# A change to a kernel

A Trainium2 kernel in Tile for eight cores. Each change is traced through the code before it is run; then its result is given, and at the end why.

## The reference

~~~python
import math
import jax, jax.numpy as jnp
from jax import lax
import numpy as np
D_MODEL = 1024
BATCH = 1
SEQ = 512
DEPTH = 1
H_A = 8
DQK_A = D_MODEL // 16
DV_A = D_MODEL // 8
QK_A = H_A * DQK_A
V_A = H_A * DV_A
CHUNK = 64
CONV_K = 4
H_B = 8
HD_B = D_MODEL // 8
W_B = H_B * HD_B
QBLK = 128
D_FF = 4 * D_MODEL
EPS = 1e-6
IN_SIZES = (QK_A, QK_A, V_A, V_A, H_A, H_A, W_B, W_B, W_B, D_MODEL, D_MODEL)
IN_COLS = sum(IN_SIZES)
kernel_name = "hybrid_mlstm_stickbreaking_block"
def rms_norm(x, g):
    xf = x.astype(jnp.float32)
    y = xf * lax.rsqrt(jnp.mean(xf * xf, axis=-1, keepdims=True) + EPS)
    return (y * g.astype(jnp.float32)).astype(x.dtype)
def head_rms_norm(x, g):
    xf = x.astype(jnp.float32)
    y = xf * lax.rsqrt(jnp.mean(xf * xf, axis=-1, keepdims=True) + EPS)
    return y * g.astype(jnp.float32)
def causal_conv(x, w):
    S = x.shape[1]
    xp = jnp.pad(x, ((0, 0), (CONV_K - 1, 0), (0, 0)))
    y = xp[:, 0:S] * w[0]
    for j in range(1, CONV_K):
        y = y + xp[:, j:j + S] * w[j]
    return y
def mlstm_chunkwise(q, k, v, i_pre, f_pre):
    B, S, H, _ = q.shape
    NC = S // CHUNK
    to_chunks = lambda a: jnp.moveaxis(a.astype(jnp.float32).reshape(B, NC, CHUNK, H, -1), 3, 1)
    q = to_chunks(q)
    k = to_chunks(k) * (DQK_A ** -0.5)
    v = to_chunks(v)
    gate = lambda a: jnp.moveaxis(a.astype(jnp.float32).reshape(B, NC, CHUNK, H), 3, 1)
    logf = jax.nn.log_sigmoid(gate(f_pre))
    ig = gate(i_pre)
    b = jnp.cumsum(logf, axis=-1)
    b_last = b[..., -1]
    a = b_last[..., None] - b + ig
    m_loc = jnp.max(a, axis=-1)
    w = jnp.exp(a - m_loc[..., None])
    S_loc = jnp.einsum('bhcs,bhcsk,bhcsv->bhckv', w, k, v)
    n_loc = jnp.einsum('bhcs,bhcsk->bhck', w, k)
    def step(carry, inp):
        S_prev, n_prev, m_prev = carry
        S_l, n_l, m_l, bl = inp
        m_new = jnp.maximum(bl + m_prev, m_l)
        sp = jnp.exp(bl + m_prev - m_new)
        sl = jnp.exp(m_l - m_new)
        S_new = sp[..., None, None] * S_prev + sl[..., None, None] * S_l
        n_new = sp[..., None] * n_prev + sl[..., None] * n_l
        return (S_new, n_new, m_new), (S_prev, n_prev, m_prev)
    init = (jnp.zeros_like(S_loc[:, :, 0]), jnp.zeros_like(n_loc[:, :, 0]), jnp.zeros_like(m_loc[:, :, 0]))
    xs = (jnp.moveaxis(S_loc, 2, 0), jnp.moveaxis(n_loc, 2, 0), jnp.moveaxis(m_loc, 2, 0), jnp.moveaxis(b_last, 2, 0))
    _, (S0, n0, m0) = lax.scan(step, init, xs)
    S0 = jnp.moveaxis(S0, 0, 2)
    n0 = jnp.moveaxis(n0, 0, 2)
    m0 = jnp.moveaxis(m0, 0, 2)
    causal = jnp.tril(jnp.ones((CHUNK, CHUNK), dtype=bool))
    D = jnp.where(causal, b[..., :, None] - b[..., None, :] + ig[..., None, :], -jnp.inf)
    b_inter = b + m0[..., None]
    m_t = jnp.maximum(b_inter, jnp.max(D, axis=-1))
    P = jnp.exp(D - m_t[..., None]) * jnp.einsum('bhctk,bhcsk->bhcts', q, k)
    inter = jnp.exp(b_inter - m_t)
    num = jnp.einsum('bhcts,bhcsv->bhctv', P, v) + inter[..., None] * jnp.einsum('bhctk,bhckv->bhctv', q, S0)
    den = jnp.sum(P, axis=-1) + inter * jnp.einsum('bhctk,bhck->bhct', q, n0)
    h = num / jnp.maximum(jnp.abs(den), jnp.exp(-m_t))[..., None]
    return jnp.moveaxis(h, 1, 3).reshape(B, S, H, DV_A)
def stick_breaking(q, k, v):
    S = q.shape[1]
    scale = HD_B ** -0.5
    outs = []
    for blk in range(S // QBLK):
        t0, t1 = blk * QBLK, (blk + 1) * QBLK
        z = jnp.einsum('bqhd,bshd->bhqs', q[:, t0:t1], k[:, :t1]) * scale
        t_idx = t0 + jnp.arange(QBLK)
        s_idx = jnp.arange(t1)
        strict = s_idx[None, :] < t_idx[:, None]
        log_keep = jnp.where(strict, jax.nn.log_sigmoid(-z), 0.0)
        suffix = lax.cumsum(log_keep, axis=3, reverse=True) - log_keep
        A = jnp.where(strict, jnp.exp(jax.nn.log_sigmoid(z) + suffix), 0.0)
        outs.append(jnp.einsum('bhqs,bshd->bqhd', A, v[:, :t1]))
    return jnp.concatenate(outs, axis=1)
def setup_float32(seed: int = 0) -> dict:
    key = jax.random.key(0)
    ks = jax.random.split(key, 15)
    n = jax.random.normal
    f32 = jnp.float32
    x = n(ks[0], (BATCH, SEQ, D_MODEL), f32)
    norm_mix_g = 1.0 + 0.1 * n(ks[1], (DEPTH, D_MODEL), f32)
    w_in = n(ks[2], (DEPTH, D_MODEL, IN_COLS), f32) * D_MODEL ** -0.5
    b_if = jnp.concatenate([0.5 * n(ks[3], (DEPTH, H_A), f32),
                            3.0 + 0.5 * n(ks[4], (DEPTH, H_A), f32)], axis=-1)
    b_gate = 0.02 * n(ks[5], (DEPTH, 2 * D_MODEL), f32)
    conv_w = n(ks[6], (DEPTH, CONV_K, 2 * QK_A), f32) * CONV_K ** -0.5
    mlstm_norm_g = 1.0 + 0.1 * n(ks[7], (DEPTH, V_A), f32)
    sb_q_norm_g = 1.0 + 0.1 * n(ks[8], (DEPTH, HD_B), f32)
    sb_k_norm_g = 1.0 + 0.1 * n(ks[9], (DEPTH, HD_B), f32)
    w_out = n(ks[10], (DEPTH, D_MODEL, D_MODEL), f32) * D_MODEL ** -0.5
    norm_mlp_g = 1.0 + 0.1 * n(ks[11], (DEPTH, D_MODEL), f32)
    w_up = n(ks[12], (DEPTH, D_MODEL, D_FF), f32) * D_MODEL ** -0.5
    w_down = n(ks[13], (DEPTH, D_FF, D_MODEL), f32) * D_FF ** -0.5
    return {"x": x, "norm_mix_g": norm_mix_g, "w_in": w_in, "b_if": b_if, "b_gate": b_gate,
            "conv_w": conv_w, "mlstm_norm_g": mlstm_norm_g, "sb_q_norm_g": sb_q_norm_g,
            "sb_k_norm_g": sb_k_norm_g, "w_out": w_out, "norm_mlp_g": norm_mlp_g,
            "w_up": w_up, "w_down": w_down}
def reference_float32(x, norm_mix_g, w_in, b_if, b_gate, conv_w, mlstm_norm_g, sb_q_norm_g, sb_k_norm_g,
              w_out, norm_mlp_g, w_up, w_down):
    B, S, _ = x.shape
    split_idx = np.cumsum(IN_SIZES)[:-1].tolist()
    for l in range(DEPTH):
        h = rms_norm(x, norm_mix_g[l])
        p = h @ w_in[l]
        q_a, k_a, v_a, o_a, i_a, f_a, q_b, k_b, v_b, g_a, g_b = jnp.split(p, split_idx, axis=-1)
        qk_a = jax.nn.silu(causal_conv(jnp.concatenate([q_a, k_a], axis=-1), conv_w[l]))
        q_a, k_a = qk_a[..., :QK_A], qk_a[..., QK_A:]
        i_pre = i_a.astype(jnp.float32) + b_if[l, :H_A].astype(jnp.float32)
        f_pre = f_a.astype(jnp.float32) + b_if[l, H_A:].astype(jnp.float32)
        h_a = mlstm_chunkwise(q_a.reshape(B, S, H_A, DQK_A), k_a.reshape(B, S, H_A, DQK_A),
                              v_a.reshape(B, S, H_A, DV_A), i_pre, f_pre)
        h_a = head_rms_norm(h_a, mlstm_norm_g[l].reshape(H_A, DV_A)).reshape(B, S, V_A)
        y_a = jax.nn.sigmoid(o_a.astype(jnp.float32)) * h_a
        qn = head_rms_norm(q_b.reshape(B, S, H_B, HD_B), sb_q_norm_g[l])
        kn = head_rms_norm(k_b.reshape(B, S, H_B, HD_B), sb_k_norm_g[l])
        y_b = stick_breaking(qn, kn, v_b.reshape(B, S, H_B, HD_B).astype(jnp.float32)).reshape(B, S, W_B)
        gates = jax.nn.sigmoid(jnp.concatenate([g_a, g_b], axis=-1).astype(jnp.float32)
                               + b_gate[l].astype(jnp.float32))
        y = gates[..., :D_MODEL] * y_a + gates[..., D_MODEL:] * y_b
        x = x + y.astype(x.dtype) @ w_out[l]
        h2 = rms_norm(x, norm_mlp_g[l])
        x = x + jnp.square(jax.nn.relu(h2 @ w_up[l])) @ w_down[l]
    return x
_drawn_inputs = setup_float32
def setup_float32(seed=0):
    import zlib
    import numpy as np
    out = dict(_drawn_inputs(seed))
    spreads = {}
    factors = {'b_gate': 8.0, 'sb_q_norm_g': 3.372, 'sb_k_norm_g': 3.151}
    for name, (base, spread) in spreads.items():
        noise = np.random.default_rng([zlib.crc32(name.encode()), seed]).standard_normal(out[name].shape)
        drawn = base * np.exp(spread * noise) if base else spread * noise
        out[name] = __import__('jax').numpy.asarray(drawn.astype(out[name].dtype))
    for name, factor in factors.items():
        out[name] = (out[name] * factor).astype(out[name].dtype)
    return out
def setup_inputs():
    return {k: jnp.asarray(v).astype(jnp.bfloat16) for k, v in setup_float32(0).items()}
def reference(**inputs):
    out = reference_float32(**{k: v.astype(jnp.float32) for k, v in inputs.items()})
    return jax.tree.map(lambda v: v.astype(jnp.bfloat16), out)
~~~

## The kernel

This version passes the check below.

~~~python
import math
from contextlib import ExitStack
from concourse import bass, mybir
from concourse.replica_groups import get_hbm_peer
BF = mybir.dt.bfloat16
F32 = mybir.dt.float32
AF = mybir.ActivationFunctionType
OP = mybir.AluOpType
GROUPS = [list(range(8))]
ET = mybir.EngineType
AX = ("core_a", "core_b", "hbm")
EPS = 1e-6
BIG = 1.0e30
def input_shard_spec():
    return {
        "mlstm_norm_g": (None, AX),
        "norm_mlp_g": (None, "hbm"),
        "w_out": (None, None, "hbm"),
        "w_up": (None, None, "hbm"),
        "w_down": (None, None, "hbm"),
    }
def bc(ap, shape):
    return ap.to_broadcast(shape)
def kernel(tc, ins, outs):
    nc = tc.nc
    PE, ACT, DVE, GP, SP = nc.tensor, nc.scalar, nc.vector, nc.gpsimd, nc.sync
    x_d = ins["x"][0]
    w_in = ins["w_in"][0].rearrange("(k p) c -> p k c", p=128)
    out = outs[0][0]
    pid = SP.partition_id()
    gpid = GP.partition_id()
    with (
        tc.sbuf_pool(name="sb", bufs=1) as sb,
        tc.psum_pool(name="ps", bufs=1) as psp,
        ExitStack() as stack,
    ):
        def S(shape, dt, name, tag=None):
            return sb.tile(shape, dt, name=name, tag=tag or name)
        def P(shape, name, b):
            return psp.tile(shape, F32, name=name, tag="b%d" % b, bufs=1)
        x_sb = S([128, 4, 1024], BF, "x_sb")
        for i in range(4):
            SP.dma_start(out=x_sb[:, i, :], in_=x_d[i * 128:(i + 1) * 128, :])
        vrow1 = S([8, 128], BF, "vrow1")
        ACT.dma_start(out=vrow1[:], in_=ins["norm_mix_g"][0].rearrange("(k p) -> k p", p=128))
        vrowA = S([2, 128], BF, "vrowA")
        vrowB = S([5, 128], BF, "vrowB")
        vrowC = S([6, 128], BF, "vrowC")
        bif = S([128, 2], BF, "bif")
        SP.dma_start(out=vrowA[0:1, :], in_=ins["sb_q_norm_g"][:, :])
        SP.dma_start(out=vrowA[1:2, :], in_=ins["sb_k_norm_g"][:, :])
        wtok = S([128, 8, 514], BF, "wtok")
        wfe = S([128, 8, 512], BF, "wfe")
        w16 = S([128, 8, 16], BF, "w16")
        def wload(dst, off):
            SP.dma_start(out=dst, in_=w_in[:, :, bass.ds(pid * 128 + off, 128)])
        wload(wtok[:, :, 256:384], 3088)
        SP.dma_start(out=w16[:], in_=w_in[:, :, 3072:3088])
        wload(wtok[:, :, 384:512], 4112)
        SP.dma_start(out=wfe[:, :, 0:64], in_=w_in[:, :, bass.ds(pid * 64, 64)])
        SP.dma_start(out=wfe[:, :, 64:128], in_=w_in[:, :, bass.ds(pid * 64 + 512, 64)])
        SP.dma_start(out=vrowB[0:4, :], in_=ins["norm_mlp_g"][0].rearrange("(k p) -> k p", p=128))
        SP.dma_start(out=vrowB[4:5, :], in_=ins["mlstm_norm_g"][:, :])
        wload(wtok[:, :, 0:128], 1024)
        wload(wtok[:, :, 128:256], 5136)
        wload(wfe[:, :, 128:256], 2048)
        wload(wfe[:, :, 256:384], 6160)
        wload(wfe[:, :, 384:512], 7184)
        half = nc.s_assert_within(pid & 1, 0, 1)
        other = nc.s_assert_within((pid + 1) & 1, 0, 1)
        wout = S([128, 8, 512], BF, "wout")
        wo_v = ins["w_out"][0].rearrange("(k p) c -> p k c", p=128)
        for k in range(0, 8, 4):
            SP.dma_start(out=wout[:, k:k + 4], in_=wo_v[:, k:k + 4])
        wup = S([128, 8, 2048], BF, "wup")
        wu_v = ins["w_up"][0].rearrange("(s k p) c -> p s k c", s=2, p=128)
        wdn = S([128, 32, 512], BF, "wdn")
        wd_v = ins["w_down"][0].rearrange("(s k p) c -> p s k c", s=2, p=128)
        def load_half(dst, src, side, a, n):
            SP.dma_start(out=dst, in_=src[:, bass.ds(side, 1), a:a + n].rearrange("p s k c -> p (s k) c"))
        for k in range(4):
            load_half(wup[:, k:k + 1], wu_v, half, k, 1)
        for k in range(4):
            load_half(wup[:, 4 + k:5 + k], wu_v, other, k, 1)
        man = tc.manual_schedule(engines={ET.PE, ET.Activation, ET.DVE, ET.Pool, ET.SP})
        stack.enter_context(man)
        ones_b = S([128, 128], BF, "ones_b")
        DVE.memset(ones_b[:], 1.0)
        negh = S([128, 8], F32, "negh")
        DVE.memset(negh[:], -0.5)
        warm = S([128, 512], BF, "warm")
        DVE.memset(warm[:], 0.0)
        zer = S([128, 512], F32, "zer")
        DVE.memset(zer[:], 0.0)
        ones_f = S([128, 128], F32, "ones_f")
        DVE.memset(ones_f[:], 1.0)
        negones = S([128, 128], BF, "negones")
        DVE.memset(negones[:], -1.0)
        vaug = S([128, 4, 129], BF, "vaug")
        DVE.memset(vaug[:, :, 128:129], 1.0)
        qkp = S([128, 515], BF, "qkp")
        DVE.memset(qkp[:, 0:3], 0.0)
        ident = S([128, 128], BF, "ident")
        GP.affine_select(out=ident[:], in_=ones_b[:], pattern=[[-1, 128]], compare_op=OP.is_equal, fill=0.0, base=0, channel_multiplier=1)
        GP.dma_start(out=bif[:], in_=ins["b_if"][:, :].rearrange("o (t h) -> o t h", t=2)[:, :, bass.ds(gpid, 1)].rearrange("o t h -> o (t h)").to_broadcast([128, 2]))
        GP.dma_start(out=vrowC[2:6, 0:64], in_=ins["conv_w"][0][:, bass.ds(gpid * 64, 64)])
        GP.dma_start(out=vrowC[2:6, 64:128], in_=ins["conv_w"][0][:, bass.ds(gpid * 64 + 512, 64)])
        GP.dma_start(out=vrowC[0:2, :], in_=ins["b_gate"][0].rearrange("(t c) -> t c", t=2)[:, bass.ds(gpid * 128, 128)])
        yrecv = S([128, 8, 128], BF, "yrecv")
        junk = S([128, 1024], BF, "junk")
        junk2 = S([128, 128], BF, "junk2")
        ACT.activation(out=junk2[:, 0:8], in_=negh[:], func=AF.Softplus)
        def warmup(n, b, cols=512):
            wp = P([128, 512], "warm_ps", b)
            for _ in range(n):
                PE.matmul(wp[:, 0:cols], lhsT=warm[:, 0:128], rhs=warm[:, 0:cols], start=True, stop=True)
        warmup(4, 5)
        vp1 = P([128, 8], "vp1", 5)
        PE.matmul(vp1[:], lhsT=vrow1[:], rhs=ident[0:8, 0:8], start=True, stop=True)
        vc1 = S([128, 8], F32, "vc1")
        hT = S([128, 8, 512], BF, "hT")
        ss = S([128, 4], F32, "ss")
        rx = S([128, 4], F32, "rx")
        vb = S([128, 4, 128], BF, "vb")
        qkn = S([128, 4, 2, 128], BF, "qkn")
        gts = S([128, 4, 2], F32, "gts")
        ssq = S([128, 2, 4], F32, "ssq")
        rq = S([128, 2, 4], F32, "rq")
        qkT = S([128, 2, 512], BF, "qkT")
        gqk = S([128, 2], F32, "gqk")
        vc = S([128, 24], F32, "vc")
        tmx = S([128, 4], F32, "tmx")
        epst = S([128, 4], F32, "epst")
        rxb16 = S([128, 4], BF, "rxb16")
        rxb = S([128, 512], BF, "rxb")
        hN = S([128, 8, 512], BF, "hN")
        u_f = S([128, 128], F32, "u_f")
        ident_f = S([128, 128], F32, "ident_f")
        neg_l = S([128, 128], BF, "neg_l")
        negm = S([128, 128], BF, "negm")
        mbig = S([128, 128], F32, "mbig")
        x_own = S([128, 512], BF, "x_own")
        pqs = [P([128, 258], "pq", 2 + i) for i in range(4)]
        tps = {}
        def sumsq(i):
            ACT.activation(out=junk[:], in_=x_sb[:, i, :], func=AF.Square, scale=1.0 / 32, accum_out=ss[:, i:i + 1])
            GP.tensor_scalar(tmx[:, i:i + 1], ss[:, i:i + 1], EPS, None, op0=OP.add)
            GP.tensor_tensor(rx[:, i:i + 1], tmx[:, i:i + 1], negh[:, 0:1], op=OP.pow)
        def xtrans(i):
            for hf in range(2):
                tp = P([128, 4, 128], "tp", hf + 6 * (i % 2))
                tps[i, hf] = tp
                for kk in range(4):
                    k = hf * 4 + kk
                    PE.matmul(tp[:, kk, :], lhsT=x_sb[:, i, k * 128:(k + 1) * 128], rhs=ident[:], start=True, stop=True)
        def xevac(i, hf):
            tp = tps[i, hf]
            dst = hT[:, hf * 4:hf * 4 + 4, i * 128:(i + 1) * 128]
            if hf == 0 or i < 3:
                DVE.tensor_tensor(dst, tp[:], bc(vc1[:, hf * 4:hf * 4 + 4].unsqueeze(2), [128, 4, 128]), op=OP.mult)
            else:
                for kk in range(4):
                    ACT.activation(out=hT[:, 4 + kk, i * 128:(i + 1) * 128], in_=tp[:, kk, :], func=AF.Copy, scale=vc1[:, 4 + kk:5 + kk])
        def proj(i, t):
            ts = slice(i * 128, (i + 1) * 128)
            sl = slice(0, 128) if t == 0 else slice(128, 258)
            for k in range(8):
                PE.matmul(pqs[i][:, sl], lhsT=hT[:, k, ts], rhs=wtok[:, k, 256 + sl.start:256 + sl.stop], start=(k == 0 and t == 0), stop=(k == 7), skip_group_check=True)
            ACT.activation(out=junk2[:], in_=pqs[i][:, t * 128:(t + 1) * 128], func=AF.Square, scale=128.0 ** -0.5, accum_out=ssq[:, t, i:i + 1])
        def qkpow(t, a, b):
            GP.tensor_tensor(rq[:, t, a:b], ssq[:, t, a:b], epst[:, a:b], op=OP.add)
            GP.tensor_tensor(rq[:, t, a:b], rq[:, t, a:b], negh[:, a:b], op=OP.pow)
        def qkscale(i):
            DVE.tensor_tensor(qkn[:, i, :, :], pqs[i][:, 0:256].rearrange("p (a b) -> p a b", a=2), bc(rq[:, :, i:i + 1], [128, 2, 128]), op=OP.mult)
        def qktrans(i2, b):
            q = P([128, 2, 2, 128], "qkT_ps", b)
            for i in range(2):
                for t in range(2):
                    PE.matmul(q[:, t, i, :], lhsT=qkn[:, 2 * i2 + i, t, :], rhs=ident[:], start=True, stop=True)
            DVE.tensor_tensor(qkT[:, :, i2 * 256:(i2 + 1) * 256], q[:].rearrange("p t i b -> p t (i b)"), bc(gqk[:].unsqueeze(2), [128, 2, 256]), op=OP.mult)
        for i in range(4):
            sumsq(i)
        DVE.tensor_copy(vc1[:], vp1[:])
        for i in range(4):
            xtrans(i)
            xevac(i, 0)
            xevac(i, 1)
        for t in range(2):
            GP.tensor_copy(wtok[:, :, 512 + t:513 + t], w16[:, :, bass.ds(gpid + 8 * t, 1)])
        GP.affine_select(out=u_f[:], in_=ones_f[:], pattern=[[1, 128]], compare_op=OP.is_ge, fill=0.0, base=0, channel_multiplier=-1)
        for i in range(4):
            proj(i, 0)
        DVE.tensor_copy(rxb16[:], rx[:])
        DVE.tensor_scalar(epst[:], tmx[:], EPS, None, op0=OP.mult)
        rxp = P([128, 512], "rxp", 1)
        for i in range(4):
            PE.matmul(rxp[:, i * 128:(i + 1) * 128], lhsT=bc(rxb16[:, i:i + 1], [128, 128]), rhs=ident[:], start=True, stop=True)
        ACT.activation(out=rxb[:], in_=rxp[:], func=AF.Copy)
        qkpow(0, 0, 4)
        vps = P([128, 32], "vps", 0)
        PE.matmul(vps[:, 0:2], lhsT=vrowA[:], rhs=ident[0:2, 0:2], start=True, stop=True, skip_group_check=True)
        PE.matmul(vps[:, 2:8], lhsT=vrowC[:], rhs=ident[0:6, 0:6], start=False, stop=True, skip_group_check=True)
        DVE.tensor_copy(gqk[:, 0:1], vps[:, 0:1])
        DVE.tensor_scalar(gqk[:, 1:2], vps[:, 1:2], 128.0 ** -0.5, None, op0=OP.mult)
        DVE.tensor_copy(vc[:, 9:15], vps[:, 2:8])
        DVE.tensor_copy(ident_f[:], ident[:])
        def norm_h(a, b):
            for k in range(a, b):
                DVE.tensor_tensor(hN[:, k, :], hT[:, k, :], rxb[:], op=OP.mult)
        norm_h(0, 2)
        hbias = S([128, 2], F32, "hbias")
        DVE.tensor_scalar(hbias[:], vc[:, 9:11], 0.5, None, op0=OP.mult)
        spf = S([128, 5], F32, "spf")
        spx = S([128, 4], F32, "spx")
        DVE.memset(spf[:, 0:1], 0.0)
        def gate_pre(i):
            DVE.scalar_tensor_tensor(gts[:, i, :], in0=pqs[i][:, 256:258], scalar=rx[:, i:i + 1], in1=bif[:], op0=OP.mult, op1=OP.add)
        for i in range(4):
            proj(i, 1)
            if i % 2 == 1:
                qkpow(1, i - 1, i + 1)
        gate_pre(0)
        norm_h(2, 4)
        gate_pre(1)
        norm_h(4, 6)
        gate_pre(2)
        gate_pre(3)
        norm_h(6, 8)
        for i in range(4):
            qkscale(i)
        GP.affine_select(out=negm[:], in_=zer[:, 0:128], pattern=[[1, 128]], compare_op=OP.is_gt, fill=-BIG, base=0, channel_multiplier=-1)
        GP.affine_select(out=neg_l[:], in_=negones[:], pattern=[[-1, 128]], compare_op=OP.is_ge, fill=0.0, base=0, channel_multiplier=1)
        GP.affine_select(out=mbig[:], in_=zer[:, 0:128], pattern=[[1, 128]], compare_op=OP.is_ge, fill=BIG, base=0, channel_multiplier=-1)
        GP.tensor_copy(x_own[:], x_sb[:].rearrange("p i (h c) -> p (i h) c", h=2)[:, bass.ds(gpid, 1), :].rearrange("p a b -> p (a b)"))
        ACT.activation(out=spf[:, 1:5], in_=gts[:, :, 1], func=AF.Softplus, scale=-1.0)
        pqk = P([128, 512], "pqk", 6)
        for k in range(8):
            PE.matmul(pqk[:], lhsT=wfe[:, k, 0:128], rhs=hN[:, k, :], start=(k == 0), stop=(k == 7))
        ACT.activation(out=qkp[:, 3:515], in_=pqk[:], func=AF.Copy)
        DVE.tensor_tensor_scan(spx[:], spf[:, 0:4], zer[:, 0:4], 0.0, op0=OP.add, op1=OP.add)
        PE.matmul(vps[:, 16:21], lhsT=vrowB[:], rhs=ident[0:5, 0:5], start=False, stop=True, skip_group_check=True)
        DVE.tensor_copy(vc[:, 0:5], vps[:, 16:21])
        cacc = S([128, 512], F32, "cacc")
        cp = [cacc] + [S([128, 512], F32, "cp%d" % j) for j in range(1, 4)]
        for j in range(4):
            ACT.activation(out=cp[j][:], in_=qkp[:, j:j + 512], func=AF.Copy, scale=vc[:, 11 + j:12 + j])
        GP.tensor_tensor(cp[0][:], cp[0][:], cp[1][:], op=OP.add)
        GP.tensor_tensor(cp[2][:], cp[2][:], cp[3][:], op=OP.add)
        GP.tensor_tensor(cp[0][:], cp[0][:], cp[2][:], op=OP.add)
        pvs = {}
        def vproj(i):
            if i % 2 == 0:
                pvs[i // 2] = P([128, 2, 256], "pv", 7 - i // 2)
            pv = pvs[i // 2]
            for k in range(8):
                PE.matmul(pv[:, i % 2, :], lhsT=hN[:, k, i * 128:(i + 1) * 128], rhs=wtok[:, k, 0:256], start=(k == 0), stop=(k == 7))
        def vevac(i2):
            pv = pvs[i2]
            DVE.tensor_copy(vaug[:, 2 * i2:2 * i2 + 2, 0:128], pv[:, :, 0:128])
            DVE.tensor_scalar(vb[:, 2 * i2:2 * i2 + 2, :], pv[:, :, 128:256], 0.5, None, op0=OP.mult)
        vproj(0)
        qktrans(0, 4)
        qktrans(1, 0)
        pBt = P([128, 512], "pBt", 6)
        pB = pBt[:, 0:4]
        PE.matmul(pB, lhsT=u_f[:], rhs=spf[:, 1:5], start=True, stop=False, skip_group_check=True)
        PE.matmul(pB, lhsT=ones_f[:], rhs=spx[:], start=False, stop=True, skip_group_check=True)
        pb = S([128, 4], F32, "pb")
        cc_ = S([128, 4], F32, "c_s")
        c16 = S([128, 4], BF, "c16")
        c32 = S([128, 4], F32, "c32")
        DVE.tensor_copy(pb[:], pB)
        DVE.tensor_tensor(cc_[:], gts[:, :, 0], pb[:], op=OP.add)
        DVE.tensor_copy(c16[:], cc_[:])
        DVE.tensor_scalar(c32[:], cc_[:], -math.log(32.0), None, op0=OP.add)
        vproj(1)
        vevac(0)
        OFF = [0, 512, 1024, 896]
        Z = [P([128, 512], "z0", 1), P([128, 512], "z1", 2), P([128, 512], "z2", 3)]
        zv = [Z[0][:, 0:512], Z[1][:, 0:384], Z[2][:, 0:256], Z[1][:, 384:512]]
        sp = S([128, 1280], BF, "sp")
        at = S([128, 1280], BF, "at")
        wt = S([128, 1280], BF, "wt")
        pt = S([128, 1280], BF, "pt")
        def blk(t, j, a=0, n=None):
            return t[:, OFF[j] + a:OFF[j] + (512 - 128 * j if n is None else a + n)]
        for j in (0, 1, 3, 2):
            PE.matmul(zv[j], lhsT=qkT[:, 1, j * 128:(j + 1) * 128], rhs=qkT[:, 0, j * 128:512], start=(j != 3), stop=False, skip_group_check=True)
            PE.matmul(zv[j][:, 0:128], lhsT=ident[:], rhs=negm[:], start=False, stop=False, skip_group_check=True)
        pcb = P([128, 512], "pcb", 5)
        for j in range(4):
            PE.matmul(pcb[:, j * 128:(j + 1) * 128], lhsT=bc(c16[:, j:j + 1], [128, 128]), rhs=ident[:], start=True, stop=True)
        mb = S([128, 512], F32, "mb")
        DVE.tensor_tensor_scan(mb[:], pcb[:], zer[:], 0.0, op0=OP.max, op1=OP.max)
        mdg = S([128, 4, 128], F32, "mdg")
        DVE.tensor_tensor(mdg[:], mb[:].rearrange("p (a b) -> p a b", a=4), bc(mbig[:].unsqueeze(1), [128, 4, 128]), op=OP.add)
        for a, b, z in ((0, 512, Z[0][:]), (512, 1024, Z[1][:]), (1024, 1280, Z[2][:, 0:256])):
            ACT.activation(out=sp[:, a:b], in_=z, func=AF.Softplus)
        th2 = S([128, 512], BF, "th2")
        ACT.activation(out=th2[:], in_=cacc[:], func=AF.Tanh, scale=0.5)
        vproj(2)
        for j in range(4):
            n = 512 - 128 * j
            PE.matmul(zv[j], lhsT=neg_l[:], rhs=blk(sp, j), start=False, stop=(j == 3), skip_group_check=True)
            for j2 in range(j + 1, 4):
                PE.matmul(zv[j][:, (j2 - j) * 128:n], lhsT=negones[:], rhs=blk(sp, j2), start=False, stop=(j2 == 3), skip_group_check=True)
        qk2 = S([64, 2, 512], BF, "qk2")
        for t in range(2):
            DVE.scalar_tensor_tensor(qk2[:, t, :], in0=th2[64 * t:64 * t + 64, :], scalar=1.0, in1=cacc[64 * t:64 * t + 64, :], op0=OP.add, op1=OP.mult)
        em = S([128, 4], F32, "em")
        mdx = S([128, 4, 128], F32, "mdx")
        GP.tensor_tensor(mdx[:], mb[:].rearrange("p (a b) -> p a b", a=4), bc(ident_f[:].unsqueeze(1), [128, 4, 128]), op=OP.mult)
        DVE.tensor_reduce(out=em[:], in_=mdx[:], op=OP.add, axis=mybir.AxisListType.X)
        GP.tensor_tensor(em[:], pb[:], em[:], op=OP.subtract)
        for j in range(4):
            ACT.activation(out=blk(wt, j, 0, 128), in_=mdg[:, j, :], func=AF.Exp, scale=-1.0, bias=c32[:, j:j + 1])
            if j < 3:
                ACT.activation(out=blk(wt, j, 128, 384 - 128 * j), in_=mb[:, (j + 1) * 128:512], func=AF.Exp, scale=-1.0, bias=c32[:, j:j + 1])
        ACT.activation(out=em[:], in_=em[:], func=AF.Exp)
        for a, b, z in ((0, 512, Z[0][:]), (512, 1024, Z[1][:]), (1024, 1280, Z[2][:, 0:256])):
            ACT.activation(out=at[:, a:b], in_=z, func=AF.Exp)
        vproj(3)
        vevac(1)
        def gate(t, b, lo=0, hi=512):
            pt_ = P([128, hi - lo], "pgate", b)
            qs = slice(lo, hi)
            for k in range(8):
                PE.matmul(pt_[:], lhsT=wfe[:, k, 128 * (t + 1):128 * (t + 2)], rhs=hN[:, k, qs], start=(k == 0), stop=(k == 7))
            if t == 0:
                ACT.activation(out=tg[:, 0, qs], in_=pt_[:], func=AF.Tanh, scale=0.5)
            else:
                ACT.activation(out=tg[:, t, qs], in_=pt_[:], func=AF.Tanh, scale=0.5, bias=hbias[:, t - 1:t])
        g4 = S([128, 1], F32, "g4")
        DVE.tensor_scalar(g4[:], vc[:, 4:5], 0.25, None, op0=OP.mult)
        tg = S([128, 3, 512], BF, "tg")
        s_ps = [P([128, 512], "s0", 0), P([128, 512], "s1", 4), P([128, 512], "s2", 5)]
        sv = [s_ps[0][:, 0:512], s_ps[1][:, 0:384], s_ps[2][:, 0:256], s_ps[1][:, 384:512]]
        for j in (0, 1, 3, 2):
            PE.matmul(sv[j], lhsT=qk2[:, 1, j * 128:(j + 1) * 128], rhs=qk2[:, 0, j * 128:512], start=True, stop=True, skip_group_check=True)
        for a, b, z in ((0, 512, s_ps[0][:]), (512, 1024, s_ps[1][:]), (1024, 1280, s_ps[2][:, 0:256])):
            DVE.tensor_tensor(pt[:, a:b], z, wt[:, a:b], op=OP.mult)
        gate(0, 7)
        numb = S([128, 4, 128], BF, "numb")
        ssn = S([128, 4], F32, "ssn")
        dd = S([128, 4], F32, "dd")
        d2 = S([128, 4], F32, "d2")
        rn = S([128, 4], F32, "rn")
        dgn = S([128, 4, 128], BF, "dgn")
        npss = []
        for i2 in range(2):
            nps = P([128, 2, 256], "nps", (6, 0)[i2])
            npss.append(nps)
            for ii in range(2):
                i = i2 * 2 + ii
                for j in range(i + 1):
                    PE.matmul(nps[:, ii, 0:129], lhsT=blk(pt, j, (i - j) * 128, 128), rhs=vaug[:, j, :], start=(j == 0), stop=(j == i))
            for ii in range(2):
                i = i2 * 2 + ii
                ACT.activation(out=junk2[:], in_=nps[:, ii, 0:128], func=AF.Square, scale=128.0 ** -0.5, accum_out=ssn[:, i:i + 1])
        dens = [nps[:, :, 128:129].rearrange("p a b -> p (a b)") for nps in npss]
        for i2 in range(2):
            DVE.tensor_tensor(dd[:, 2 * i2:2 * i2 + 2], dens[i2], em[:, 2 * i2:2 * i2 + 2], op=OP.max)
        for i2 in range(2):
            DVE.scalar_tensor_tensor(dd[:, 2 * i2:2 * i2 + 2], in0=dens[i2], scalar=-1.0, in1=dd[:, 2 * i2:2 * i2 + 2], op0=OP.mult, op1=OP.max)
        DVE.scalar_tensor_tensor(d2[:], in0=dd[:], scalar=EPS, in1=dd[:], op0=OP.mult, op1=OP.mult)
        DVE.tensor_tensor(rn[:], ssn[:], d2[:], op=OP.add)
        GP.tensor_tensor(rn[:], rn[:], negh[:, 0:4], op=OP.pow)
        DVE.tensor_copy(numb[:, 0:2, :], npss[0][:, :, 0:128])
        DVE.tensor_copy(numb[:, 2:4, :], npss[1][:, :, 0:128])
        gate(1, 4)
        gto = S([128, 512], BF, "gto")
        DVE.tensor_scalar(gto[:], tg[:, 0, :], 1.0, g4[:], op0=OP.add, op1=OP.mult)
        for i in range(4):
            DVE.tensor_scalar(dgn[:, i, :], ident[:], rn[:, i:i + 1], None, op0=OP.mult)
        ga = S([128, 512], BF, "ga")
        DVE.scalar_tensor_tensor(ga[:], in0=tg[:, 1, :], scalar=1.0, in1=gto[:], op0=OP.add, op1=OP.mult)
        yb_ps = P([128, 512], "yb_ps", 1)
        for j in range(4):
            PE.matmul(yb_ps[:, j * 128:512], lhsT=vb[:, j, :], rhs=blk(at, j), start=(j == 0), stop=(j == 3), skip_group_check=True)
        gate(2, 5, 0, 256)
        ya_ps = P([128, 512], "ya_ps", 2)
        for i in range(4):
            PE.matmul(ya_ps[:, i * 128:(i + 1) * 128], lhsT=numb[:, i, :], rhs=dgn[:, i, :], start=True, stop=True)
        gate(2, 3, 256, 512)
        t1 = S([128, 512], BF, "t1")
        t2 = S([128, 512], BF, "t2")
        ysend = S([128, 8, 128], BF, "ysend")
        ysv = ysend[:].rearrange("p (g h) t -> p g h t", h=2)
        DVE.tensor_tensor(t1[:], ya_ps[:], ga[:], op=OP.mult)
        for a, b in ((0, 256), (256, 512)):
            g0, g1, qs = a // 128, b // 128, slice(a, b)
            DVE.scalar_tensor_tensor(t2[:, qs], in0=tg[:, 2, qs], scalar=1.0, in1=yb_ps[:, qs], op0=OP.add, op1=OP.mult)
            DVE.tensor_tensor(ysv[:, g0:g1], bc(t1[:, qs].rearrange("p (g t) -> p g t", t=128).unsqueeze(2), [128, g1 - g0, 2, 128]), bc(t2[:, qs].rearrange("p (g t) -> p g t", t=128).unsqueeze(2), [128, g1 - g0, 2, 128]), op=OP.add)
        DVE.tensor_copy(wdn[0:1, 0, 0:1], ysend[0:1, 7, 0:1])
        for k in (0, 4):
            load_half(wdn[:, k:k + 4], wd_v, half, k, 4)
        with tc.collective(replica_groups=GROUPS, shared_outs=[yrecv[:]], sems=1) as cc:
            (r,) = cc.sems
            inc = cc.remote_dma_broadcast_einops(yrecv[:], ysend[:], remote_sem=r, rearrange="R p S f -> S p R f")
            cc.wait_inc(r, inc, acquire=[yrecv[:]])
        h2 = S([128, 4, 128], BF, "h2")
        h2r = S([128, 4, 128], BF, "h2r")
        x2b = S([128, 4, 128], BF, "x2b")
        x2s = S([128, 4, 128], BF, "x2s")
        uS = S([128, 2050], BF, "uS")
        uR = S([128, 2050], BF, "uR")
        sqf = S([128, 4], F32, "sqf")
        r2 = S([128, 1], F32, "r2")
        x2h = S([128, 512], F32, "x2h")
        NP = 2
        CW = 512 // NP
        gsend = [S([128, CW], BF, "gs%d" % c) for c in range(NP)]
        grecv = [S([128, 8, CW], BF, "gr%d" % c) for c in range(NP)]
        outv = out.rearrange("(g p) (h c) -> p g h c", p=128, h=2)
        xps = [P([128, 2, 128], "x2ps", 6), P([128, 2, 128], "x2ps", 7)]
        for m in range(4):
            PE.matmul(xps[m // 2][:, m % 2, :], lhsT=x_own[:, m * 128:(m + 1) * 128], rhs=ident[:], start=(m % 2 == 0), stop=False, skip_group_check=True)
        warmup(6, 0)
        with tc.collective(replica_groups=GROUPS, shared_outs=[h2r[:], uR[:]] + [g[:] for g in grecv], sems=3 + NP) as cc:
            def pair(dst, src, sem):
                for arm in tc.SwitchCoreId([ET.Pool], n=128):
                    p = get_hbm_peer(arm.pa)
                    cc.remote_dma(dst, src, remote_sem=sem, pid=p.peer_pid, routing_id=p.peer_routing_id, dma_engine_mask=p.peer_dma_mask)
                cc.wait_inc(sem, 16, acquire=[dst])
            for m2 in range(2):
                xp = xps[m2]
                for mm in range(2):
                    m = m2 * 2 + mm
                    for rr in range(8):
                        PE.matmul(xp[:, mm, :], lhsT=wout[:, rr, m * 128:(m + 1) * 128], rhs=yrecv[:, rr, :], start=False, stop=(rr == 7), skip_group_check=True)
                ms = slice(2 * m2, 2 * m2 + 2)
                DVE.tensor_tensor(h2[:, ms, :], xp[:], bc(vc[:, ms].unsqueeze(2), [128, 2, 128]), op=OP.mult)
                ACT.activation(out=x2s[:, ms, :], in_=xp[:], func=AF.Square)
                ACT.activation(out=x2b[:, ms, :], in_=xp[:], func=AF.Copy)
            pair(h2r[:], h2[:], cc.sems[0])
            DVE.tensor_copy(wdn[0:1, 8, 0:1], h2[0:1, 0, 0:1])
            for k in (8, 12):
                load_half(wdn[:, k:k + 4], wd_v, half, k, 4)
            for k in range(0, 16, 4):
                load_half(wdn[:, 16 + k:20 + k], wd_v, other, k, 4)
            ups = [P([128, 4, 128], "up", b) for b in (4, 0, 1, 2)]
            def up_part(f4, ks, src, k0):
                for ff in range(4):
                    f = f4 * 4 + ff
                    for k in ks:
                        PE.matmul(ups[f4][:, ff, :], lhsT=wup[:, k, f * 128:(f + 1) * 128], rhs=src[:, k - k0, :], start=(k == 0 and ff == 0), stop=(k == 7), skip_group_check=True)
            up_part(0, (0, 1), h2, 0)
            up_part(0, (2, 3), h2, 0)
            for f4 in range(1, 4):
                up_part(f4, (0, 1, 2, 3), h2, 0)
            sq = P([128, 1], "sq", 5)
            for k in range(4):
                PE.matmul(sq[:], lhsT=x2s[:, k, :], rhs=ones_b[:, 0:1], start=(k == 0), stop=(k == 3))
            DVE.tensor_copy(sqf[:, 0:1], sq[:])
            DVE.tensor_copy(uS[:, 2048:2049], sqf[:, 0:1])
            DVE.tensor_tensor(uS[:, 2049:2050], sqf[:, 0:1], uS[:, 2048:2049], op=OP.subtract)
            xt = P([128, 4, 128], "xt", 3)
            for mm in range(4):
                PE.matmul(xt[:, mm, :], lhsT=x2b[:, mm, :], rhs=ident[:], start=True, stop=True)
            ACT.activation(out=x2h[:], in_=xt[:].rearrange("p a b -> p (a b)"), func=AF.Copy)
            for f4 in range(4):
                up_part(f4, (4, 5, 6, 7), h2r, 4)
                rl = sb.tile([128, 512], F32, name="rl", tag="rl", bufs=2)
                ACT.activation(out=rl[:], in_=ups[f4][:].rearrange("p a b -> p (a b)"), func=AF.Relu)
                DVE.tensor_tensor(uS[:, f4 * 512:(f4 + 1) * 512], rl[:], rl[:], op=OP.mult)
                if f4 % 2 == 1:
                    us = slice(f4 * 512 - 512, 2050 if f4 == 3 else 1024)
                    pair(uR[:, us], uS[:, us], cc.sems[1 + f4 // 2])
            dns = [P([128, CW], "dn", (6, 7)[c]) for c in range(NP)]
            def down(c, side):
                src = (uS, uR)[side]
                for f in range(16):
                    PE.matmul(dns[c][:], lhsT=src[:, f * 128:(f + 1) * 128], rhs=wdn[:, side * 16 + f, c * CW:(c + 1) * CW], start=(f == 0 and side == 0), stop=(f == 15 and side == 1))
            for c in range(NP):
                down(c, 0)
            DVE.tensor_tensor(sqf[:, 1:2], uR[:, 2048:2049], uR[:, 2049:2050], op=OP.add)
            DVE.tensor_tensor(sqf[:, 2:3], sqf[:, 0:1], sqf[:, 1:2], op=OP.add)
            DVE.tensor_scalar(r2[:], sqf[:, 2:3], 1.0 / 1024, EPS, op0=OP.mult, op1=OP.add)
            DVE.reciprocal(r2[:], r2[:])
            for c in range(NP):
                down(c, 1)
                DVE.scalar_tensor_tensor(gsend[c][:], in0=dns[c][:], scalar=r2[:], in1=x2h[:, c * CW:(c + 1) * CW], op0=OP.mult, op1=OP.add)
                inc = cc.remote_dma_broadcast_einops(grecv[c][:], gsend[c][:], remote_sem=cc.sems[3 + c], repeat="R p f -> S p R f")
                cc.wait_inc(cc.sems[3 + c], inc, acquire=[grecv[c][:]])
                gv = grecv[c][:].rearrange("p (g h) f -> p g h f", h=2)
                for h, eng in ((0, SP), (1, ACT)):
                    eng.dma_start(out=outv[:, :, h, c * CW:(c + 1) * CW], in_=gv[:, :, h, :])
~~~

## The check

Each version is built for the chip and then run in the instruction-level simulator with its race detector on. The run must end, and the outputs must be finite and agree with the reference within bounds. A version can fail by a data race, a semaphore race, a deadlock, NaN or inf, wrong values, a read of memory that it has not written, or a refusal by the build. The simulator fills memory that was never written with NaN and refuses most reads of bytes that still belong to an earlier tile. Tile gives a tile its slot at its first write; tiles of one tag take their slots in the order in which the code first writes them, while other ready work may be reordered; a deadlock over slots is found when the kernel is built.

## Change 1, to the kernel above

~~~diff
--- before.py
+++ after.py
@@ -29,6 +29,8 @@
     out = outs[0][0]
     pid = SP.partition_id()
     gpid = GP.partition_id()
+    ppid = PE.partition_id()
+    poff = nc.s_assert_within((ppid & 1) * 256, 0, 256)
     with (
         tc.sbuf_pool(name="sb", bufs=1) as sb,
         tc.psum_pool(name="ps", bufs=1) as psp,
@@ -470,7 +472,7 @@
             def down(c, side):
                 src = (uS, uR)[side]
                 for f in range(16):
-                    PE.matmul(dns[c][:], lhsT=src[:, f * 128:(f + 1) * 128], rhs=wdn[:, side * 16 + f, c * CW:(c + 1) * CW], start=(f == 0 and side == 0), stop=(f == 15 and side == 1))
+                    PE.matmul(dns[c][:], lhsT=src[:, f * 128:(f + 1) * 128], rhs=wdn[:, side * 16 + f, bass.ds(poff, CW)] if c else wdn[:, side * 16 + f, c * CW:(c + 1) * CW], start=(f == 0 and side == 0), stop=(f == 15 and side == 1))
             for c in range(NP):
                 down(c, 0)
             DVE.tensor_tensor(sqf[:, 1:2], uR[:, 2048:2049], uR[:, 2049:2050], op=OP.add)
~~~

### Trace

1. The hunks:
 - Hunk 1 adds `ppid = PE.partition_id()` and `poff = nc.s_assert_within((ppid & 1) * 256, 0, 256)`. It adds a register value on the tensor engine, with no tile, bank, tag or semaphore.
 - Hunk 2 changes the moving operand in `down`. For c = 0 it stays `wdn[:, side * 16 + f, 0:256]`. For c = 1 it goes from the static `256:512` to `bass.ds(poff, CW)`. `lhsT`, the output `dns[c]` (tags b6 and b7), and `start`/`stop` stay the same.

2. Hunk 1, range and legality. `ppid` runs 0..7, so `ppid & 1` is 0 or 1 and `poff` is 0 or 256. Both lie within the asserted 0..256. The form resembles `half = nc.s_assert_within(pid & 1, 0, 1)`. The value is made on PE and used only in `PE.matmul`, so no register crosses engines. It is computed before `tc.manual_schedule`, as `pid` and `gpid` are. Can a matmul take its moving operand at a register-held offset? No printed matmul in the earlier version does so. `GP.tensor_copy(wtok[...], w16[:, :, bass.ds(gpid + 8 * t, 1)])` shows a compute instruction doing it on another engine. The Trainium skill's SBUF page treats a start address held in a register as a case that exists, and gives no ban for PE. Some doubt over the build remains.

3. Hunk 2, shape and bounds. `wdn` is [128, 32, 512] BF. With one integer index and `bass.ds(poff, 256)` the operand is [128, 256], contiguous. Its end is 256 or 512 columns, so it stays in the row. Byte offsets are 0 or 512 within the row, multiples of the 2-byte element. The output `dns[1]` is [128, 256] F32, or 1 KiB, within one 2 KiB bank. The shapes match.

4. Hunk 2, ordering and written bytes. Does the new read reach bytes that are not yet loaded? `wdn` rows 0..15 are filled by `load_half(wdn[:, k:k + 4], wd_v, half, k, 4)` for k = 0, 4 and then 8, 12. Rows 16..31 are filled by the loads with `other`. Each moves all 512 columns, so either window is written by the same DMA. `down(0, 0)` already needs columns 0:256 of the same rows. No later write to `wdn` exists, so a dependency on the wider possible range adds no cycle. The small DVE writes into `wdn` precede the DMAs over those rows. No race or unwritten read follows.

5. Accumulation. For c = 1, side 0, f = 0, `start` is true. The other 31 matmuls have `start` false, and the last (side 1, f = 15) has `stop`. The c = 0 group is in b6 and the c = 1 group in b7. These are different banks, so neither start clears the other's bits. This closes unchanged.

6. Values: is the column window of c = 1 meant to depend on the core's parity? `w_down` is sharded `(None, None, "hbm")`, so each core's input already has 512 of the 1024 columns, and `wdn` holds those 512. Parity in the loads chooses only the row half: `half` goes to rows 0..15 and `other` to 16..31, matching `uS` and `uR`. Columns are not rotated by `load_half`, since its slice keeps the whole c axis.

7. By hand, with c = 1:
 - Core 1: `poff` = 256, rhs is `wdn[:, side*16+f, 256:512]`, as before.
 - Core 0: `poff` = 0, rhs is `wdn[:, side*16+f, 0:256]` at f = 0, at f = 7 and at f = 15, on both sides. Thus `dns[1]` equals `dns[0]` on cores 0, 2, 4 and 6.

8. Does a consumer expect that swap? `gsend[c]` adds `x2h[:, c * CW:(c + 1) * CW]`, which for c = 1 is the residual of columns 256:512. `grecv[1]` goes to `outv[:, :, h, 256:512]` on all cores. Nothing uses `poff` again. Output columns 256..511 of the h = 0 half therefore get the right residual plus the MLP sum of columns 0..255.

9. Size of the error. With normalised `h2` and weights scaled by D_MODEL^-0.5 and D_FF^-0.5, the pre-activation is about unit normal. relu squared has second moment about 1.5, so the MLP term has standard deviation near 1.2. The replaced term belongs to other, independent columns. The difference is of order 1.7, over a quarter of the output and all tokens. It is finite and no rounding matter.

10. Weighing. Bounds, order, banks and written bytes close. The certain fault on every schedule is the wrong column window on even cores. The lesser doubt is a builder refusal of the register-offset matmul operand, which no line shows. The forecast is that the run ends with finite outputs that disagree with the reference.

Verdict before the run: it gives wrong values (chance of passing: 2 in 100).

### Result

The version gave wrong values.

~~~text
AssertionError: relative error 5.082037e-01 > 2e-2
assert 0.5082037206282126 < 0.02
~~~

## Trying a fix

Steps 7 and 8 found it: on even cores `poff` 0 makes `dns[1]` repeat `dns[0]`, hence 0.508 against 0.02. The repair carries the parity-dependent window through both values of `c`, the `x2h` residual and the output columns, keeping the register offset.

~~~diff
--- before.py
+++ after.py
@@ -31,5 +31,7 @@
     gpid = GP.partition_id()
     ppid = PE.partition_id()
-    poff = nc.s_assert_within((ppid & 1) * 256, 0, 256)
+    dpid = DVE.partition_id()
+    poff = [nc.s_assert_within(((ppid + 1) & 1) * 256, 0, 256), nc.s_assert_within((ppid & 1) * 256, 0, 256)]
+    doff = [nc.s_assert_within(((dpid + 1) & 1) * 256, 0, 256), nc.s_assert_within((dpid & 1) * 256, 0, 256)]
     with (
         tc.sbuf_pool(name="sb", bufs=1) as sb,
@@ -473,5 +475,5 @@
                 src = (uS, uR)[side]
                 for f in range(16):
-                    PE.matmul(dns[c][:], lhsT=src[:, f * 128:(f + 1) * 128], rhs=wdn[:, side * 16 + f, bass.ds(poff, CW)] if c else wdn[:, side * 16 + f, c * CW:(c + 1) * CW], start=(f == 0 and side == 0), stop=(f == 15 and side == 1))
+                    PE.matmul(dns[c][:], lhsT=src[:, f * 128:(f + 1) * 128], rhs=wdn[:, side * 16 + f, bass.ds(poff[c], CW)], start=(f == 0 and side == 0), stop=(f == 15 and side == 1))
             for c in range(NP):
                 down(c, 0)
@@ -482,8 +484,9 @@
             for c in range(NP):
                 down(c, 1)
-                DVE.scalar_tensor_tensor(gsend[c][:], in0=dns[c][:], scalar=r2[:], in1=x2h[:, c * CW:(c + 1) * CW], op0=OP.mult, op1=OP.add)
+                DVE.scalar_tensor_tensor(gsend[c][:], in0=dns[c][:], scalar=r2[:], in1=x2h[:, bass.ds(doff[c], CW)], op0=OP.mult, op1=OP.add)
                 inc = cc.remote_dma_broadcast_einops(grecv[c][:], gsend[c][:], remote_sem=cc.sems[3 + c], repeat="R p f -> S p R f")
                 cc.wait_inc(cc.sems[3 + c], inc, acquire=[grecv[c][:]])
                 gv = grecv[c][:].rearrange("p (g h) f -> p g h f", h=2)
                 for h, eng in ((0, SP), (1, ACT)):
-                    eng.dma_start(out=outv[:, :, h, c * CW:(c + 1) * CW], in_=gv[:, :, h, :])
+                    oc = (c if h else 1 - c) * CW
+                    eng.dma_start(out=outv[:, :, h, oc:oc + CW], in_=gv[:, :, h, :])
~~~

Even cores now compute columns 256:512 then 0:256, odd cores the reverse. The residual follows each window, and `h` identifies the sender's parity, so the four output stores cover every column once. The first run built a register-offset matmul operand. New risks are the DVE register and its read of `x2h`, both small, with no added SBUF tile or semaphore. Chance of passing: 88 in 100.

The patched version passed the check.

The pass confirms that window, residual and store now agree on both parities; the patched version was not run on a chip. The patch cures the fault and keeps a core-dependent PE offset, extending it to c = 0. It gives up the fixed column order and needs a DVE register for `x2h`. The hunks were run only together, so none is proven alone. Storing `x2h` in window order could replace the DVE offset; the output columns would still have to follow the window (not run).

## Why change 1 failed

The deciding rule comes from the code: the weight columns that a matmul reads must be those of the residual added to its output and of the store. Before the change, `down`, `x2h` and `outv` all used `c * CW:(c + 1) * CW`, so the `"hbm"` shard of `w_down` alone chose by parity which columns `down` reads, and each core covered its own 512 once. A chip would read the same wrong columns and be harmed (not run).

The trace in hindsight. The forecast was right. Steps 6 to 8 decided it and hold. One slip, harmless: step 4 says "`down(0, 0)` already needs columns 0:256 of the same rows" after speaking of rows 0..31. That call has side 0 and reads rows 0..15; rows 16..31 are read by `down(0, 1)`. The 32 matmuls, one start, banks b6 and b7, and the quarter of the output recount correctly. Step 2 left a doubt about a register-held offset on a matmul; the first run reached the comparison, so the build accepted it. The patched version keeps such an offset, takes one on DVE too, and passes. No second fault showed.

To carry over. When a change makes a matmul's weight-column offset depend on the core, work it out for an even and an odd core and compare it with the columns of the residual and of the store. Check first whether the input's sharding has already made that split.
